# A change to a kernel

A Trainium2 kernel in raw Bass. Each change is traced through the code before it is run; then its result is given, and at the end why.

## The inputs

From the reference program:

~~~python
D_MODEL = 1024
BATCH = 1
SEQ = 1024
DEPTH = 1
DEC_BATCH = 8
DEC_SEQ = 1
PAST_LEN = 8192
PAGE_SIZE = 128
D_MIX = 2 * D_MODEL
D_SSD = D_MIX // 2
SSD_HEAD_DIM = 64
SSD_HEADS = D_SSD // SSD_HEAD_DIM
SSD_STATE = 128
SSD_GROUPS = 2
CONV_K = 4
SSD_CONV_DIM = D_SSD + 2 * SSD_GROUPS * SSD_STATE
D_MLSTM = D_MIX - D_SSD
MLSTM_HEADS = 4
MLSTM_DK = D_MLSTM // MLSTM_HEADS
MLSTM_DV = D_MLSTM // MLSTM_HEADS
CHUNK = 128
PEER_HEADS = 8
PEER_NKEYS = 128
PEER_EXPERTS = PEER_NKEYS * PEER_NKEYS
PEER_DKEY = 256
PEER_TOPK = 16
PEER_BLOCK = 256
ALPHA = (2.0 * DEPTH) ** 0.25
BETA = (8.0 * DEPTH) ** -0.25
LN_EPS = 1e-5
IN_SPLITS = (D_SSD, SSD_CONV_DIM, SSD_HEADS, D_MLSTM, D_MLSTM, D_MLSTM, MLSTM_HEADS, MLSTM_HEADS)
IN_COLS = sum(IN_SPLITS)
kernel_name = 'hybrid_ssd_mlstm_peer_step'
~~~

The reference program's inputs, by name, type and shape:

~~~text
x_prompt: float32 [1, 1024, 1024]
x_sample: float32 [8, 1, 1024]
state_ssd: float32 [1, 8, 16, 64, 128]
state_ssd_conv: float32 [1, 8, 3, 1536]
state_mlstm_c: float32 [1, 8, 4, 256, 256]
state_mlstm_n: float32 [1, 8, 4, 256]
state_mlstm_m: float32 [1, 8, 4]
state_mlstm_conv: float32 [1, 8, 3, 1024]
w_in: float32 [1, 1024, 5656]
conv_ssd_w: float32 [1, 4, 1536]
conv_ssd_b: float32 [1, 1536]
dt_bias: float32 [1, 16]
a_log: float32 [1, 16]
d_skip: float32 [1, 16]
ssd_norm_g: float32 [1, 1024]
conv_m_w: float32 [1, 4, 1024]
conv_m_b: float32 [1, 1024]
w_mq: float32 [1, 4, 256, 256]
w_mk: float32 [1, 4, 256, 256]
b_igate: float32 [1, 4]
b_fgate: float32 [1, 4]
mlstm_norm_g: float32 [1, 4, 256]
w_out: float32 [1, 2048, 1024]
ln1_g: float32 [1, 1024]
ln1_b: float32 [1, 1024]
peer_wq: float32 [1, 1024, 2048]
peer_keys: float32 [1, 8, 2, 128, 128]
peer_u: float32 [1, 16384, 1024]
peer_v: float32 [1, 16384, 1024]
ln2_g: float32 [1, 1024]
ln2_b: float32 [1, 1024]
~~~

## The kernel

This version passes the check below. Parts that the changes do not touch are left out, as marked.

~~~python
import concourse.bass as bass
from concourse import mybir
from concourse.alu_op_type import AluOpType as ALU
from contextlib import ExitStack
import numpy as np
P = 128
D = 1024
KD = D // P
SEQ = 1024
CH = 128
NCH = SEQ // CH
NSMP = 8
NTOK = SEQ + NSMP
NPAD = SEQ + CH
NH, HD, NST, NG = 16, 64, 128, 2
MH, DK = 4, 256
KT = DK // P
NCT = 20
BT0, CT0, UT0 = 8, 10, 12
PH, NK, TOPK = 8, 128, 16
NE = NK * NK
NHC = 2 * PH
TAPS = 4
TW = 512
NTB = 3 * D // TW
TN = NTOK // 3
# ... lines 27 to 30 left out
R_NACS, R_M, R_WLOG, R_DT, R_G, R_MT, NROW = 0, 16, 20, 24, 40, 44, 48
NB = 4
class Chain:
    def __init__(self, eng, sem, base=0, plain=None):
        self.eng, self.sem, self.base, self.plain, self.n = eng, sem, base, plain, 0
# ... lines 36 to 39 left out
    def link_plain(self, ins):
        self.link(ins)
        self.eng.sem_inc(self.plain, 1)
# ... lines 43 to 53 left out
def free(eng, sem, value):
    if not isinstance(value, int) or value > 0:
        eng.wait_ge(sem, value)
def build(nc, a, o):
    f32, f32r = mybir.dt.float32, mybir.dt.float32r
    ACT = mybir.ActivationFunctionType
    def dram(name, shape, dt=f32):
        return nc.dram_tensor(name, shape, dt).ap()
    cht_d = dram("cht_d", (NCH, P, NCT, CH))
    chs_d = dram("chs_d", (P, NCT, NSMP))
    tok_d = dram("tok_d", (6, NTOK, 512))
    rows_d = dram("rows_d", (NCH, NROW, CH))
    rows_s_d = dram("rows_s_d", (NROW, NSMP))
    wp_d = dram("wp_d", (NHC, P, KD, NK))
    mixt_d = dram("mixt_d", (NPAD // CH, P, 16, CH))
    bc_d = dram("bc_d", (NSMP, 4, P))
    top = ExitStack()
    with top:
        phase_sems = []
        def sem(name):
            phase_sems.append(nc.alloc_semaphore(name=name))
            return phase_sems[-1]
        def end_phase():
            nc.clear_and_free_semaphores(phase_sems)
            nc.all_engine_barrier()
            phase_sems.clear()
        PB = top.enter_context(nc.psum_tensor("PB", [P, 8, 512], f32))
# ... lines 81 to 89 stand in the diff
                wtk1 = [sbt(f"wtk{part}1", [P, KD, TW], f32r) for part in "hl"]
                stg = [sbt(f"stg{i}", [P, TW]) for i in range(6)]
                smp, ssum = sbt("smp", [NSMP, 4, TW]), sbt("ssum", [NSMP, TW])
                wqt1 = sbt("wqt1", [P, D])
            wch = [[sb(f"wch{part}{i}", [P, KD, P], f32r) for part in "hl"] for i in range(2)]
            wcr = [sb(f"wcr{i}", [P, KD, P]) for i in range(2)]
            xp = [sb(f"xp{i}", [P, TAPS - 1 + SEQ]) for i in range(2)]
            dtr = sb("dtr", [NH, NTOK])
            ir = sb("ir", [MH, NTOK])
            fr = sb("fr", [MH, NTOK])
            t1 = sb("t1", [NH, NTOK])
            t2_all, mrun_all = sb("t2", [P, NTOK]), sb("mrun", [P, NTOK])
# ... lines 102 to 112 stand in the diff
            zros = sb("zros", [16, CH])
            mcar = sb("mcar", [MH, NCH + 1])
            m0s = sb("m0s", [MH, NSMP])
            ea = sb("ea", [NH, 1])
            wqt = [sb("wqt0", [P, D]), wqt1]
            kyt = [sb(f"kyt{i}", [P, NK]) for i in range(2)]
            xsm = sb("xsm", [P, KD, NSMP])
            xst = [wtr[:, :, :].rearrange("p k n -> p (k n)")[:, n * NTOK:(n + 1) * NTOK] for n in range(3)] + [c[:, :] for c in cv]
            xst += [t2_all[:, :], mrun_all[:, :]]
            NX = len(xst)
            wrp = [w[:, :, 0:P] for w in wtk[0]]
            wrow = wqt[0][:, :].rearrange("p (k n) -> p k n", k=KD)
            wps = [c[:, 0:KD * NK] for c in cv]
# ... lines 126 to 131 left out
            s_th, s_tp = ([sem(f"tok_weights_{what}{i}") for i in range(2)] for what in ("high_part", "split"))
# ... lines 133 to 138 left out
            s_st = [sem(f"chan_stored{i}") for i in range(2)]
# ... lines 140 to 142 left out
            s_tm = [sem(f"tok_product{i}") for i in range(6)]
# ... lines 144 to 148 left out
            s_ps = [sem(f"wp_stored{i}") for i in range(4)]
# ... lines 150 to 153 left out
            s_sm, s_su, s_sf = ([sem(f"smp_{what}{i}") for i in range(2)] for what in ("parts", "summed", "done"))
            s_id0, s_id = sem("ident_zeroed"), sem("ident_ready")
            with nc.Block() as block:
                @block.sync
                def _(sp):
# ... lines 159 to 161 left out
                    for k in range(KD):
                        free(sp, s_xl, k - NX + 1)
                        sp.dma_start(xst[k % NX], a["x_t"][:, k, :]).then_inc(s_x[k % NX], 16)
                    sp.dma_start(xsm[:, :, :], a["x_t"][:, :, SEQ:NTOK]).then_inc(s_xs, 16)
                    sp.dma_start(gb[:, :], a["gate_b"]).then_inc(s_gb, 16)
                    sp.dma_start(m0s[:, :], a["m_state"]).then_inc(s_gb, 16)
                    def tok_load(j):
                        if j:
                            sp.wait_ge(s_tp[(j - 1) % 2], (j + 1) // 2)
                            sp.wait_ge(s_sm[(j - 1) % 2], (j + 1) // 2)
                        sp.dma_start(wtr[:, :, :], a["w_tok"][j, :, :, :]).then_inc(s_tw[j % 2], 16)
                    sp.wait_ge(s_xl, KD)
                    tok_load(0)
                    for i in range(NCT // 2):
                        if i + 1 < NCT // 2:
# ... lines 177 to 190 left out
                            sp.wait_ge(s_rs, 16 * 14)
                        if n < 2:
                            free(sp, s_pm[n + 2], j)
                        else:
                            sp.wait_ge(s_pm[n - 2], j + 1)
                        sp.dma_start(wqt[q][:, :], a["wq_t"][4 * j + n, :, :]).then_inc(s_pw[n], 16)
                        sp.dma_start(kyt[q][:, :], a["keys_t"][4 * j + n, :, :]).then_inc(s_pw[n], 16)
                    for j in range(NTB):
                        for n in range(4):
                            if n == 2 and j + 1 < NTB:
# ... lines 201 to 206 stand in the diff
                        return (xs[0], ws[0]), (xs[0], ws[1]), (xs[1], ws[0])
                    pe.wait_ge(s_rp, 1)
                    def row_terms(k, low):
                        for part in range(3):
                            for u, (x, w) in enumerate(terms((xh, xl), wrp)):
                                if (u == 2) == low:
                                    last = nc.tensor.matmul(PB[:, 5 + part, 0:TN], w[:, k, :], x[:, k, part * TN:(part + 1) * TN],
                                                            start=k == 0 and u == 0, stop=k == KD - 1 and u == 2)
                        return last
                    for k in range(KD + 1):
                        if k < KD:
# ... lines 218 to 223 left out
                    for i in steps(pe, NCT // 2):
                        for q in range(2):
# ... lines 226 to 229 left out
                            for part in range(3):
                                for k in range(KD):
                                    for u, (x, w) in enumerate(terms((xh, xl), wch[q])):
                                        last = nc.tensor.matmul(PB[:, 3 * q + part, 0:TN], w[:, k, :], x[:, k, part * TN:(part + 1) * TN],
                                                                start=k == 0 and u == 0, stop=k == KD - 1 and u == 2)
                            last.then_inc(s_mm[q], 1)
                    def w_product(i, n):
# ... lines 237 to 242 left out
                        for k in range(KD):
                            last = nc.tensor.matmul(two(6)[:, k * NK:(k + 1) * NK], wqt[q][:, k * P:(k + 1) * P],
# ... lines 245 to 247 left out
                    for i in range(NTB // 2):
                        for u in range(18):
                            q, t, b = u // 9, (u - 1) % 9, u % 6
                            if i == 0 and u % 3 == 0 and u < 6:
                                pe.wait_ge(s_ev[u // 3], NCT // 2)
                            if t == NCH:
                                pe.wait_ge(s_tp[q], i + 1)
                            free(pe, s_te[b], 3 * i + u // 6)
                            if t < NCH:
                                for k in range(KD):
                                    for v, (x, w) in enumerate(terms((xh, xl), wtk[q])):
                                        last = nc.tensor.matmul(PB[:, b, 0:TW], x[:, k, t * CH:(t + 1) * CH], w[:, k, :],
                                                                start=k == 0 and v == 0, stop=k == KD - 1 and v == 2)
                            else:
                                for k in range(0, KD, 4):
                                    for g in range(4):
                                        last = nc.tensor.matmul(PB[32 * g:32 * g + NSMP, b, 0:TW], xsm[:, k + g, :], wtr[:, k + g, :],
                                                                start=k == 0, stop=k == KD - 4, tile_position=(0, 32 * g))
                            last.then_inc(s_tm[b], 1)
                            if u % 9 in (2, 4, 6, 8) and 2 * i + q < NHC // 4:
                                w_product(2 * i + q, u % 9 // 2 - 1)
                @block.scalar
                def _(act):
                    for k in range(KD):
# ... lines 272 to 274 left out
                    for dst, lo in ((dtr, 0), (ir, 32), (fr, 64)):
                        last = nc.scalar.copy(dst[:, :].rearrange("p (a n) -> p a n", a=3), PB[lo:lo + dst.shape[0], 5:8, 0:TN])
# ... lines 277 to 285 left out
                    for i in steps(act, NCT // 2):
                        for q in range(2):
# ... lines 288 to 298 left out
                            nc.scalar.activation(cv[q][:, :], cv[q][:, :], ACT.Silu).then_inc(s_si[q], 1)
                            act.wait_ge(s_si[q], i + 1)
                            act.dma_start(cht_d[:, :, bass.ds(2 * i + q, 1), :].rearrange("c p a t -> p (c a) t"),
                                          cv[q][:, 0:SEQ].rearrange("p (c t) -> p c t", t=CH)).then_inc(s_st[q], 16)
                            act.dma_start(chs_d[:, bass.ds(2 * i + q, 1), :].rearrange("p a t -> p (a t)"), cv[q][:, SEQ:NTOK]).then_inc(s_st[q], 16)
                    act.wait_ge(s_rr, 1)
                    for src, r, n in ((nacs, R_NACS, NH), (mrun, R_M, MH), (wlog, R_WLOG, MH),
                                      (dtr, R_DT, NH), (ir, R_G, MH), (mt, R_MT, MH)):
                        act.dma_start(rows_d[:, r:r + n, :].rearrange("c r t -> r c t"), src[0:n, 0:SEQ].rearrange("r (c t) -> r c t", t=CH)).then_inc(s_rs, 16)
                        act.dma_start(rows_s_d[r:r + n, :], src[0:n, SEQ:NTOK]).then_inc(s_rs, 16)
                    act.dma_start(o["p_m"], mcar[:, NCH:NCH + 1]).then_inc(s_rs, 16)
                    act.dma_start(o["s_m"], mt[:, SEQ:NTOK]).then_inc(s_rs, 16)
                    def w_store(i, n):
                        q = n % 2
                        act.wait_ge(s_pm[n], i + 1)
                        if i == 0 and n < 2:
                            act.wait_ge(s_st[q], 32 * NCT // 2)
                        if n < 2:
                            free(act, s_ps[n + 2], 16 * i)
                        else:
                            act.wait_ge(s_ps[n - 2], 16 * (i + 1))
                        nc.scalar.copy(wps[q], two(6)).then_inc(s_pe[n], 1)
                        act.wait_ge(s_pe[n], i + 1)
                        act.dma_start(wp_d[bass.ds(4 * i + n, 1), :, :, :].rearrange("a p k n -> p (a k) n"),
                                      wps[q].rearrange("p (k n) -> p k n", k=KD)).then_inc(s_ps[n], 16)
                    def tok_out(i, u, n, b):
                        t = (u - 1) % 9
                        act.dma_start(tok_d[2 * i + u // 9, t * CH:t * CH + n, :], stg[b][0:n, :]).then_inc(s_ts[b], 16)
                    act.wait_ge(s_rs, 16 * 14)
                    for q in range(2):
                        act.wait_ge(s_cs[q], 32 * NCT // 2)
                    for i, func in enumerate((ACT.Silu, ACT.Copy, ACT.Sigmoid)):
                        for u in range(18):
                            q, t, b = u // 9, (u - 1) % 9, u % 6
                            act.wait_ge(s_tm[b], 3 * i + u // 6 + 1)
                            free(act, s_ts[b], 16 * (3 * i + u // 6))
                            if t < NCH:
                                nc.scalar.activation(stg[b][:, :], PB[:, b, 0:TW], func).then_inc(s_te[b], 1)
                                act.wait_ge(s_te[b], 3 * i + u // 6 + 1)
                                tok_out(i, u, CH, b)
                            else:
                                for g in range(4):
                                    last = nc.scalar.copy(smp[:, g, :], PB[32 * g:32 * g + NSMP, b, 0:TW])
                                last.then_inc(s_sm[q], 1)
                                act.wait_ge(s_sm[q], i + 1)
                                act.sem_inc(s_te[b], 1)
# ... lines 345 to 351 left out
                    for q in range(2):
                        act.wait_ge(s_st[q], 32 * NCT // 2)
                        act.wait_ge(s_cs[q], 32 * NCT // 2)
                    for n in range(4):
                        act.wait_ge(s_ps[n], 16 * NHC // 4)
                    for b in range(6):
                        act.wait_ge(s_ts[b], 16 * 3 * NTB // 2)
                @block.gpsimd
                def _(pool):
                    nc.gpsimd.memset(ident[:, :], 0.0).then_inc(s_id0, 1)
# ... lines 362 to 365 left out
                    def split(parts, src, half, done, n):
                        pool.sem_inc(s_go, 1)
                        nc.gpsimd.tensor_copy(parts[0][:, :, :], src).then_inc(half, 1)
                        pool.wait_ge(half, n)
# ... lines 370 to 372 left out
                    for i in steps(pool, NCT // 2):
                        for q in range(2):
                            pool.wait_ge(s_w[q], 16 * (i + 1))
                            free(pool, s_mm[q], i)
                            if isinstance(i, int) and q:
                                pool.wait_ge(s_xl, KD)
                            split(wch[q], wcr[q][:, :, :], s_ch[q], s_cp[q], i + 1)
                    for i in range(NTB // 2):
                        for q in range(2):
                            pool.wait_ge(s_tw[q], 16 * (i + 1))
                            if (i, q) == (0, 1):
                                for n in range(2):
                                    pool.wait_ge(s_mm[n], NCT // 2)
                                    pool.wait_ge(s_cv[n], NCT // 2)
                                    pool.wait_ge(s_cs[n], 32 * NCT // 2)
                            free(pool, s_tm[(2, 5)[q]], 3 * i - 1 + q)
                            split(wtk[q], wtr[:, :, :], s_th[q], s_tp[q], i + 1)
                @block.vector
                def _(dve):
# ... lines 392 to 398 left out
                    for k in range(KD):
# ... lines 400 to 403 left out
                    nc.vector.tensor_scalar(dtr[:, :], dtr[:, :], gb[0:NH, 0:1], None, ALU.add)
# ... lines 405 to 408 left out
                    def sums():
# ... lines 410 to 413 left out
                        for c in range(NCH):
                            s = slice(c * CH, (c + 1) * CH)
                            nc.vector.tensor_tensor_scan(nacs[:, s], ones[0:NH, :], t2[:, s], 0.0, ALU.mult, ALU.add)
                            nc.vector.tensor_tensor_scan(bcs[:, s], ones[0:MH, :], fr[:, s], 0.0, ALU.mult, ALU.add)
                        nc.vector.tensor_copy(nacs[:, SEQ:NTOK], t2[:, SEQ:NTOK])
                        ch.link(nc.vector.tensor_copy(bcs[:, SEQ:NTOK], fr[:, SEQ:NTOK]))
                    def maxima():
# ... lines 421 to 427 left out
                        s = slice(SEQ, NTOK)
# ... lines 429 to 431 left out
                    for i in steps(dve, NCT // 2):
                        cc = Chain(dve, s_e1, 6 * i)
                        for q in range(2):
                            dve.wait_ge(s_ev[q], i + 1)
                            dve.wait_ge(s_cw[q], 32 * (i + 1))
                            free(dve, s_st[q], 32 * i)
                            for tap in range(TAPS):
                                w = cw[q][:, tap:tap + 1]
                                for out, src in ((cv[q][:, 0:SEQ], xp[q][:, tap:tap + SEQ]),
                                                 (cv[q][:, SEQ:NTOK], xps[q][:, tap, :])):
# ... lines 442 to 447 left out
                            last.then_inc(s_cv[q], 1)
                            if isinstance(i, int):
                                (sums, maxima)[q]()
                    for i in steps(dve, NTB // 2):
                        for q in range(2):
                            dve.wait_ge(s_sm[q], i + 1)
                            nc.vector.tensor_reduce(ssum[:, :], smp[:, :, :].rearrange("p g n -> p n g"), mybir.AxisListType.X, ALU.add).then_inc(s_su[q], 1)
        end_phase()
        s_wo = [nc.alloc_semaphore(name=f"w_out{n}") for n in range(4)]
        with ExitStack() as late:
# ... lines 458 to 470 stand in the diff
    V, S, G, T = nc.vector, nc.scalar, nc.gpsimd, nc.tensor
    B = NSMP
    def sb(name, shape, dt=f32):
        return ctx.enter_context(nc.sbuf_tensor(name, shape, dt))
    def sb2(name, shape):
        return [sb(f"{name}{q}", shape) for q in range(2)]
    wmq, wmk = sb("wmq", [P, MH, KT, DK]), sb("wmk", [P, MH, KT, DK])
    rb = sb("rb", [P, R_DT, CH])
    vb0, cs0, st0, bb0 = sb("vb0", [P, D]), sb("cs0", [P, MH * KT, DK]), sb("st0", [P, 8, NST]), sb("bb0", [P, 4 * P])
    cht = sb("cht", [P, NCT, CH])
    qT, kT = sb("qT", [P, MH * KT, CH]), sb("kT", [P, MH * KT, CH])
    L = sb("L", [P, NH + MH, CH])
    def heads(ap, n):
        return ap.rearrange("p (h n) -> p h n", n=n)
    def wide(ap, n):
        return ap.unsqueeze(2).to_broadcast([ap.shape[0], ap.shape[1], n])
    gs, gm, dsk = sb("gs", [P, D]), sb("gm", [P, D]), sb("dsk", [P, NH])
    maskp, onec = sb("maskp", [P, CH]), sb("onec", [P, 1])
    zo = sb("zo", [P, 4, 512])
    v1 = sb("v1", [P, MH, DK + 1])
    rows = sb("rows", [NROW, CH])
    cols = sb2("cols", [P, NROW])
    e_ea, e_wi, e_em = sb2("e_ea", [P, NH]), sb2("e_wi", [P, MH]), sb2("e_em", [P, MH])
    e_hd, e_wo = sb2("e_hd", [P, NH]), sb2("e_wo", [P, MH])
    e_de, e_ws = sb2("e_de", [P, NH]), sb2("e_ws", [P, MH])
# ... lines 496 to 498 left out
    hT, cst, nst = sb("hT", [P, D]), sb("cst", [P, MH * KT, DK + 1]), sb("nst", [P, MH * KT])
    ysb, yst, sq, og = (sb(n, [P, D]) for n in ("ysb", "yst", "sq", "og"))
    nx, num = sb("nx", [P, MH, DK + 1]), sb("num", [P, MH, DK + 1])
# ... lines 502 to 504 left out
    chs = sb("chs", [P, NCT, B])
    rsb = sb("rsb", [P, NROW, B])
    dts, dsc = sb("dts", [P, 8, B]), sb("dsc", [P, 8])
    scl = sb("scl", [P, 36, B])
    nas, wos, ks, dxt, qs = (scl[:, lo:hi, :] for lo, hi in ((0, 8), (8, 12), (12, 20), (20, 28), (28, 36)))
# ... lines 510 to 512 left out
    cs, vb = [cs0, sb("cs1", [P, MH * KT, DK])], [vb0, sb("vb1", [P, D])]
    t3, t4 = sb("t3s", [P, 8, NST]), sb("t4s", [P, MH * KT, DK])
    ns, pr, red = sb("ns", [P, 8, B]), sb("pr", [P, 8, B]), sb("red", [P, 8])
    ysc, ych = sb("ysc", [P, 8, B]), sb("ych", [P, 8, B])
    nrow = sb("nrow", [P, DK])
    e_ems, den_s = sb("e_ems", [B, MH]), sb("den_s", [B, 8])
    z_s, o_s, y_s, num_s = dx[0:B, :], xdt[0:B, :], xtok[0:B, :], yst[0:B, :]
    num_d = nc.dram_tensor("num_d", (B, D), f32).ap()
    s = {n: sem("scan_" + n) for n in (
        "w wqk setup mask rows ch rb v zo pe_a pe_b pe_bk act_k pe_kk pe_st pe_tr pe_y pe_ys pe_hn pe_ni pe_nx pe_c1 pe_c2 "
        "act_xt act_small act_l act_qk act_l2 act_mt act_nx pool_l pool_arg pool_xdec pool_dx pool_hs pool_og "
        "dve_xdt dve_kw dve_mm dve_att dve_y dve_ys dve_h dve_num dve_var act_ln act_rs dve_c1 dve_c2 dve_mix "
        "outs stored passed pad mt0").split()}
    ss = {n: sem("smp_" + n) for n in (
        "ld zo bct bcc bcd qk qkc exp arg nst cur decay outer st_new red c_new summed num numc num_out num_in den end").split()}
# ... lines 528 to 535 left out
    def masked_rows(pool, i):
        pool.wait_ge(s["rb"], 16 * (i + 1))
        free(pool, s["pe_ni"], i)
        G.tensor_tensor(L[:, :, :], rb[:, 0:NH + MH, :],
                        maskp[:, :].unsqueeze(1).to_broadcast([P, NH + MH, CH]), ALU.add).then_inc(s["pool_l"], 1)
    def head_out(dve, ch, r, em, n, y, num, qn, den, og, meanwhile=None):
        for h in range(MH):
            V.bn_stats(stt[0:r, h, :], num[:, h, 0:DK])
# ... lines 544 to 556 left out
        for h in range(MH):
            last = V.tensor_scalar(num[:, h, 0:DK], num[:, h, 0:DK],
# ... lines 559 to 562 left out
        V.tensor_tensor(heads(mix[0:r, D:2 * D], DK), num[:, :, 0:DK], heads(og, DK), ALU.mult).then_inc(s["dve_mix"], 1)
# ... lines 564 to 568 left out
    def mix_transposes(pe, r, n):
        pe.wait_ge(s["dve_mix"], n + 1)
        for j in range(16):
            last = T.transpose(PB[:, 4 + j // 4, (j % 4) * CH:(j % 4) * CH + r], mix[0:r, j * P:(j + 1) * P], ident[0:r, 0:r])
        last.then_inc(s["pe_tr"], 1)
    def mix_store(act, r, n):
# ... lines 575 to 582 left out
        act.dma_start(mixt_d[n], mixT[:, :, :]).then_inc(s["stored"], 16)
    def sample_stores(eng, n):
        eng.wait_ge(ss["numc"], n + 1)
        for h in range(MH):
            eng.dma_start(num_d[n:n + 1, h * DK:(h + 1) * DK], nrow[32 * h + n:32 * h + n + 1, :]).then_inc(ss["num_out"], 16)
# ... lines 588 to 590 left out
        eng.dma_start(o["s_ssd"][bass.ds(n, 1)].rearrange("b (j p) n -> p (b j) n", p=P), st[n % 2][:, :, :]).then_inc(s_out[n % 2], 16)
    def by_head(ap):
        return ap.rearrange("p (h k) b -> p h k b", k=KT)
    def groups(ap):
        return ap.rearrange("p (g r) n -> p g r n", g=NG)
    with nc.Block() as block:
        @block.sync
        def _(sp):
            for i, q in pairs():
                free(sp, s["pe_a"], i)
                sp.dma_start(rows[:, :], rows_d[i]).then_inc(s["rows"], 16)
# ... lines 602 to 615 stand in the diff
                free(sp, s["pe_c2"], i)
# ... lines 617 to 622 stand in the diff
                sp.dma_start(st[q][:, :, :], a["ssd_state"][bass.ds(i, 1)].rearrange("b (j p) n -> p (b j) n", p=P)).then_inc(s_in[q], 16)
                sp.dma_start(bb[q][:, :], bc_d[bass.ds(i, 1)].rearrange("b a n -> (b a n)").partition_broadcast(P)).then_inc(s_in[q], 16)
                sp.dma_start(cs[q][:, :, :], a["c_state"][bass.ds(i, 1)].rearrange("b (j p) v -> p (b j) v", p=P)).then_inc(s_in[q], 16)
                sp.dma_start(vb[q][:, :].rearrange("p (j n) -> p j n", j=2),
                             tok_d[2:4, bass.ds(i + SEQ, 1), :].rearrange("j b n -> (j b) n").partition_broadcast(P)).then_inc(s_in[q], 16)
                free(sp, s["dve_mix"], i)
                sp.sem_inc(s["passed"], 1)
                for j in (0, 4):
                    sp.dma_start(zo[:, j // 2:j // 2 + 2, :], tok_d[j:j + 2, bass.ds(i * CH, CH), :].rearrange("j t n -> t j n")).then_inc(s["zo"], 16)
            def late_w_out(n):
                sp.dma_start(wo[:, 4 * n:4 * n + 4, :], a["w_out"][:, 4 * n:4 * n + 4, :]).then_inc(s_wo[n], 16)
# ... lines 634 to 643 left out
            for dst, j in ((z_s, 0), (o_s, 4)):
                sp.dma_start(dst.rearrange("p (j n) -> p j n", j=2),
                             tok_d[j:j + 2, SEQ:NTOK, :].rearrange("j t n -> t j n")).then_inc(ss["zo"], 16)
            sp.wait_ge(s["pe_ys"], NCH)
# ... lines 648 to 654 left out
            sp.dma_start(mt0[:, :, :], mixt_d[0, :, 0:12, :]).then_inc(s["mt0"], 16)
            sp.wait_ge(s["mt0"], 16)
            sp.wait_ge(s_wo[3], 16)
        @block.tensor
        def _(pe):
            def sample_start():
                pe.wait_ge(ss["ld"], 16 * 9)
                for g in range(4):
                    last = T.transpose(PB[0:B, 6, g * P:(g + 1) * P], chs[:, BT0 + g, :], ident[:, :])
                last.then_inc(ss["bct"], 1)
                for w, bank in ((wmq, 4), (wmk, 5)):
                    for h in range(MH):
                        for e in range(KT):
                            for k in range(KT):
                                last = T.matmul(PB[:, bank, (h * KT + e) * B:(h * KT + e + 1) * B], w[:, h, k, e * P:(e + 1) * P],
                                                chs[:, UT0 + h * KT + k, :], start=k == 0, stop=k == KT - 1)
                last.then_inc(ss["qk"], 1)
                pe.wait_ge(ss["qkc"], 1)
            def sample_num(n):
                pe.wait_ge(ss["c_new"], n + 1)
                for e in range(2):
                    for k in range(KT):
                        for h in range(MH):
# ... lines 678 to 684 stand in the diff
                pe.sem_inc(s["passed"], 1)
                T.transpose(PB[:, 2, 256:256 + NROW], rows[:, :], ident[0:NROW, 0:NROW])
                pe.wait_ge(s["ch"], 16 * (i + 1))
                for g in range(NG):
                    T.transpose(PB[:, 2, g * NST:(g + 1) * NST], cht[:, BT0 + g, :], ident[:, :])
                for g in range(NG):
                    T.matmul(PB[:, 3, g * CH:(g + 1) * CH], cht[:, BT0 + g, :], cht[:, CT0 + g, :], start=True, stop=True)
                for j in range(8):
                    last = T.transpose(two(0)[:, j * P:(j + 1) * P], cht[:, j, :], ident[:, :])
# ... lines 694 to 699 stand in the diff
                        for e in range(KT):
                            for k in range(KT):
                                last = T.matmul(two(b)[:, (h * KT + e) * CH:(h * KT + e + 1) * CH],
                                                w[:, h, k, e * P:(e + 1) * P], cht[:, UT0 + h * KT + k, :],
                                                start=k == 0, stop=k == KT - 1)
                    last.then_inc(s[done], 1)
                pe.wait_ge(s["act_k"], i + 1)
                pe.sem_inc(s["passed"], 1)
                for j in range(MH * KT):
                    last = T.transpose(two(0)[:, j * P:(j + 1) * P], kT[:, j, :], ident[:, :])
                last.then_inc(s["pe_kk"], 1)
                pe.wait_ge(s["act_qk"], i + 1)
                for h in range(MH):
                    for k in range(KT):
                        last = T.matmul(PB[:, 2, h * CH:(h + 1) * CH], kT[:, h * KT + k, :], qT[:, h * KT + k, :],
                                        start=k == 0, stop=k == KT - 1)
# ... lines 716 to 722 left out
                for h in range(NH):
                    last = T.matmul(two(0)[:, h * HD:(h + 1) * HD], L[:, h, :], xdt[:, h * HD:(h + 1) * HD], start=True, stop=True)
# ... lines 725 to 727 left out
                for g in range(NG):
                    last = T.matmul(PB[:, 4 + g, :], cht[:, CT0 + g, :], hT[:, g * 512:(g + 1) * 512], start=True, stop=True)
                last.then_inc(s["pe_ys"], 1)
# ... lines 731 to 739 left out
                for h in range(MH):
                    for k in range(KT):
                        last = T.matmul(PB[:, h, 0:DK + 1], qT[:, h * KT + k, :], cst[:, h * KT + k, :], start=k == 0, stop=k == KT - 1)
# ... lines 743 to 746 left out
                for h in range(MH):
                    last = T.matmul(PB[:, 4 + h, 0:DK + 1], L[:, NH + h, :], v1[:, h, :], start=True, stop=True)
                last.then_inc(s["pe_ni"], 1)
                pe.wait_ge(s["act_nx"], i + 1)
                for j in range(4):
                    last = T.matmul(PB[:, j, 0:DK + 1], kw[:, j * P:(j + 1) * P], v1[:, j // KT, :], start=True, stop=True)
                last.then_inc(s["pe_c1"], 1)
                pe.wait_ge(s["dve_num"], i + 1)
                for j in range(4, 8):
                    last = T.matmul(PB[:, j, 0:DK + 1], kw[:, j * P:(j + 1) * P], v1[:, j // KT, :], start=True, stop=True)
# ... lines 757 to 761 left out
            for h in range(MH):
                for k in range(KT):
                    T.matmul(PB[0:B, 0, h:h + 1], pr[:, h * KT + k, :], onec[:, :], start=k == 0, stop=k == KT - 1)
            for j in range(8):
                T.matmul(two(4)[0:B, j * P:(j + 1) * P], ysc[:, j, :], ident[:, :], start=True, stop=False)
                last = T.matmul(two(4)[0:B, j * P:(j + 1) * P], ych[:, j, :], ident[:, :], start=False, stop=True)
            last.then_inc(ss["den"], 1)
            def first_mix(j):
                if j % 4 == 0:
                    pe.wait_ge(s_wo[j // 4], 16)
                for h in range(2):
                    T.matmul(PB[:, 2 + h, :], mt0[:, j, :], wo[:, j, h * 512:(h + 1) * 512], start=j == 0, stop=False)
            pe.wait_ge(s["mt0"], 16)
            pe.wait_ge(ss["numc"], NCH)
            for j in range(3):
                first_mix(j)
            pe.wait_ge(ss["end"], 1)
            mix_transposes(pe, P, NCH - 1)
            for j in range(3, 9):
                first_mix(j)
            pe.wait_ge(s["act_mt"], NCH)
            mix_transposes(pe, B, NCH)
            for j in range(9, 12):
                first_mix(j)
# ... lines 786 to 801 stand in the diff
                S.copy(bcsb[:, :], PB[0:B, 6, :]).then_inc(ss["bcc"], 1)
                act.wait_ge(ss["bcc"], 1)
                act.dma_start(bc_d.rearrange("b a n -> b (a n)"), bcsb[:, :]).then_inc(ss["bcd"], 16)
                S.activation(nas, nas, ACT.Exp, scale=-1.0)
                S.activation(wos, rsb[:, R_WLOG:R_WLOG + MH, :], ACT.Exp)
                S.activation(e_ems[:, :], e_ems[:, :], ACT.Exp, scale=-1.0)
                act.wait_ge(ss["arg"], 1)
                S.activation(wss[:, :, :], wss[:, :, :], ACT.Exp).then_inc(ss["exp"], 1)
                act.wait_ge(ss["qk"], 1)
                S.copy(qs.rearrange("p a b -> p (a b)"), PB[:, 4, 0:64])
                S.activation(ks.rearrange("p a b -> p (a b)"), PB[:, 5, 0:64], ACT.Copy, scale=DK ** -0.5).then_inc(ss["qkc"], 1)
            def sample_out(n):
                act.wait_ge(ss["num"], n + 1)
                free(act, ss["num_out"], 64 * n)
                S.copy(nrow[:, :], PB[:, 2, 0:DK]).then_inc(ss["numc"], 1)
# ... lines 817 to 819 left out
            act.wait_ge(s["setup"], 1)
            for i, q in pairs():
# ... lines 822 to 827 left out
                S.copy(xtok[:, :], two(0)).then_inc(s["act_xt"], 1)
                act.wait_ge(s["act_xt"], i + 1)
                act.wait_ge(s["rb"], 16 * (i + 1))
                S.activation(e_ea[q][:, :], cols[q][:, R_NACS:R_NACS + NH], ACT.Exp, scale=-1.0)
                S.activation(e_wi[q][:, :], cols[q][:, R_WLOG:R_WLOG + MH], ACT.Exp)
                S.activation(e_em[q][:, :], cols[q][:, R_MT:R_MT + MH], ACT.Exp, scale=-1.0)
                S.activation(e_hd[q][:, :], rb[:, R_NACS:R_NACS + NH, CH - 1], ACT.Exp, scale=-1.0)
                S.activation(e_wo[q][:, :], rb[:, R_WLOG:R_WLOG + MH, CH - 1], ACT.Exp)
# ... lines 836 to 841 left out
                for h in range(NH):
                    if h == 2:
                        act.wait_ge(s["pe_bk"], i + 1)
                        free(act, s["pe_st"], i)
                        S.activation(kT[:, :, :].rearrange("p a n -> p (a n)"), two(6), ACT.Copy, scale=DK ** -0.5).then_inc(s["act_k"], 1)
                    if h == 10:
                        act.wait_ge(s["pe_b"], i + 1)
                        free(act, s["pe_nx"], i)
                        S.copy(qT[:, :, :].rearrange("p a n -> p (a n)"), two(4)).then_inc(s["act_qk"], 1)
                    last = S.activation(L[:, h, :], L[:, h, :], ACT.Exp, scale=-1.0, bias=cols[q][:, R_NACS + h:R_NACS + h + 1])
                last.then_inc(s["act_l"], 1)
                for h in range(MH):
                    last = S.activation(L[:, NH + h, :], L[:, NH + h, :], ACT.Exp, scale=-1.0, bias=cols[q][:, R_G + h:R_G + h + 1])
# ... lines 855 to 867 left out
                for h in range(MH):
                    if h == 2:
                        act.wait_ge(s["pe_nx"], i + 1)
                        free(act, s["dve_num"], i)
                        for g in range(MH):
                            last = S.activation(nx[:, g, :], PB[:, g, 0:DK + 1], ACT.Copy, scale=e_wi[q][:, g:g + 1])
# ... lines 874 to 888 left out
            S.copy(y_s, two(4)[0:B, :]).then_inc(ss["end"], 1)
            act.wait_ge(s["dve_c2"], NCH)
            S.copy(nst[:, :].unsqueeze(2), cst[:, :, DK:DK + 1]).then_inc(ss["nst"], 1)
            act.dma_start(o["p_ssd"], hT[:, :]).then_inc(s["outs"], 16)
            act.dma_start(o["p_c"], cst[:, :, 0:DK]).then_inc(s["outs"], 16)
            act.wait_ge(ss["nst"], 1)
            act.dma_start(o["p_n"], nst[:, :]).then_inc(s["outs"], 16)
            act.dma_start(o["s_n"], ns[:, :, :]).then_inc(s["outs"], 16)
# ... lines 897 to 904 left out
        def _(pool):
# ... lines 906 to 910 left out
            for i, q in pairs():
# ... lines 912 to 914 left out
                G.tensor_tensor(e_ws[q][:, :], cols[q][:, R_G:R_G + MH], rb[:, R_M:R_M + MH, CH - 1], ALU.subtract).then_inc(s["pool_arg"], 1)
                if i == 0:
                    pool.wait_ge(s["w"], 48)
                    pool.wait_ge(s["setup"], 1)
                pool.wait_ge(s["dve_xdt"], i + 1)
                free(pool, s["dve_y"], i)
                G.tensor_tensor(heads(dx[:, :], HD), heads(xtok[:, :], HD), wide(dsk[:, :], HD), ALU.mult).then_inc(s["pool_dx"], 1)
                pool.wait_ge(s["act_small"], i + 1)
                free(pool, s["pe_hn"], i)
                G.tensor_tensor(heads(xdec[:, :], HD), heads(xdt[:, :], HD), wide(e_de[q][:, :], HD), ALU.mult).then_inc(s["pool_xdec"], 1)
# ... lines 925 to 927 left out
                pool.wait_ge(s["pe_ys"], i + 1)
                G.tensor_tensor(heads(hT[:, :], HD), heads(hT[:, :], HD), wide(e_hd[q][:, :], HD), ALU.mult).then_inc(s["pool_hs"], 1)
# ... lines 930 to 932 left out
        def _(dve):
# ... lines 934 to 936 left out
            V.memset(v1[:, :, DK:DK + 1], 1.0).then_inc(s["setup"], 1)
            dve.wait_ge(s["setup"], 1)
            cp = Chain(dve, c_p, 0, s["passed"])
            def sample_start():
                dve.wait_ge(ss["ld"], 16 * 9)
                V.tensor_tensor(wss[:, :, :], rsb[:, R_G:R_G + MH, :], rsb[:, R_M:R_M + MH, :], ALU.subtract).then_inc(ss["arg"], 1)
# ... lines 943 to 949 left out
                V.tensor_tensor(pr[:, :, :], ns[:, :, :], qs, ALU.mult).then_inc(ss["cur"], 1)
# ... lines 951 to 960 left out
            for i, q in pairs():
# ... lines 962 to 965 left out
                V.tensor_tensor(heads(xdt[:, :], HD), heads(xtok[:, :], HD), wide(cols[q][:, R_DT:R_DT + NH], HD), ALU.mult).then_inc(s["dve_xdt"], 1)
                dve.wait_ge(s["act_small"], i + 1)
                dve.wait_ge(s["pe_kk"], i + 1)
                V.tensor_tensor(heads(kw[:, :], DK), heads(two(0), DK), wide(e_ws[q][:, :], DK), ALU.mult).then_inc(s["dve_kw"], 1)
# ... lines 970 to 976 left out
                V.tensor_tensor(L[:, NH:NH + MH, :], L[:, NH:NH + MH, :], heads(PB[:, 2, :], CH), ALU.mult).then_inc(s["dve_att"], 1)
# ... lines 978 to 989 left out
                V.tensor_tensor(ysb[:, :], two(0), dx[:, :], ALU.add).then_inc(s["dve_y"], 1)
                dve.wait_ge(s["pe_ys"], i + 1)
                V.tensor_tensor(heads(yst[:, :], HD), heads(two(4), HD), wide(e_ea[q][:, :], HD), ALU.mult).then_inc(s["dve_ys"], 1)
                dve.wait_ge(s["pool_hs"], i + 1)
                dve.wait_ge(s["pe_hn"], i + 1)
                V.tensor_tensor(hT[:, :], hT[:, :], two(6), ALU.add).then_inc(s["dve_h"], 1)
# ... lines 996 to 1001 left out
                V.tensor_tensor(num[:, :, :], PB[:, 4:8, 0:DK + 1], nx[:, :, :], ALU.add).then_inc(s["dve_num"], 1)
# ... lines 1003 to 1024 left out
def build_peer(nc, a, o, L_):
# ... lines 1026 to 1028 left out
    PB, ident, two, sem, wo, s_wo = (L_[k] for k in ("PB", "ident", "two", "sem", "wo", "s_wo"))
    mixt_d, wp_d = (L_[k] for k in ("mixt_d", "wp_d"))
# ... lines 1031 to 1045 left out
    def dram(name, shape, dt=f32):
# ... lines 1047 to 1075 left out
    with ExitStack() as ctx:
        def sb(name, shape, dt=f32):
            return ctx.enter_context(nc.sbuf_tensor(name, shape, dt))
        with ExitStack() as first:
            first.enter_context(nc.sbuf_tensor("wo_hold", [P, 16, D], f32))
            wp = first.enter_context(nc.sbuf_tensor("wp", [P, NHC, KD, NK], f32))
        with ExitStack() as second:
            def sb2(name, shape):
                return second.enter_context(nc.sbuf_tensor(name, shape, f32))
# ... lines 1085 to 1169 left out
        with nc.Block() as block:
            @block.sync
            def _(sp):
                def load_mt(p, g):
                    m = 4 * p + g - 3
                    free(sp, s["mixg"], m - 1)
                    sp.dma_start(mt[:, m % 2, :, :],
                                 mixt_d[ORDER[p], :, 4 * g:4 * g + 4, :]).then_inc(s_mt[m % 2], 16)
# ... lines 1178 to 1183 left out
                def wide(dst, name, done):
                    sp.dma_start(dst, a[name].partition_broadcast(P)).then_inc(done, 16)
# ... lines 1186 to 1192 left out
                def load_first_gixv(part):
                    sp.wait_ge(s["ix0"], part + 1)
                    free(sp, s_gixv[0], 64 * part)
                    for e in range(2):
                        for g in range(2):
                            sp.dma_start(gixv[0][64 * e:64 * e + 64, 64 * g + 16 * part:64 * g + 16 * part + 16],
                                         gixu[0][64 * g:64 * g + 64, 64 * e + 16 * part:64 * e + 16 * part + 16]).then_inc(s_gixv[0], 16)
# ... lines 1200 to 1239 left out
                def load_xs(n):
                    sp.dma_start(x1s[n % len(x1s)], x1_d[SEQ + n, :].partition_broadcast(P)).then_inc(s_xs[n % len(x1s)], 16)
# ... lines 1242 to 1344 left out
            def _(pool):
# ... lines 1346 to 1355 left out
                def gather_v(v):
# ... lines 1357 to 1363 left out
                    pool.sem_inc(s["passed"], 1)
                    at = 64 * e + 8 * h + m
                    gather(vbf[:, v % NB, :], "peer_v", (gixv if v < PE_ROWS else gixu)[n][:, at:at + 1], s_v[v % NB])
                for t in range(SLOTS):
# ... lines 1368 to 1376 left out
                    pool.sem_inc(s["passed"], 1)
# ... lines 1378 to 1390 left out
                for b in range(NSMP):
# ... lines 1392 to 1395 left out
                    pool.sem_inc(s["passed"], 1)
                    gather((vbf if b < NB else ub)[:, b % NB, :], "peer_v", ixs[:, b:b + 1], s_vs[b])
            @block.vector
            def _(dve):
                ch = Chain(dve, c_p, 0, s["passed"])
                def norm1(p, step):
                    if step == 0:
                        dve.wait_ge(s["mixg"], 4 * p + 1)
                        dve.wait_ge(s["xr"], 16 * (p + 1))
                        V.scalar_tensor_tensor(x1[:, :], x1[:, :], ALPHA, two(2), ALU.mult, ALU.add).then_inc(s["stt"], 1)
# ... lines 1406 to 1426 left out
                def past(n):
                    dve.wait_ge(c_p, n)
                    dve.sem_inc(s["passed"], 1)
# ... lines 1430 to 1532 left out
                def add_sums(r):
                    dve.wait_ge(s["pv"], min((r + 1) * CH, PE_ROWS) // 2)
                    if r < 2:
                        V.scalar_tensor_tensor(acc[r], x1g[r], ALPHA, two(0), ALU.mult, ALU.add).then_inc(s["ysum"], 1)
                    else:
                        V.tensor_tensor(acc[r], acc[r], two(0), ALU.add).then_inc(s["ysum"], 1)
# ... lines 1539 to 1693 left out
            def _(act):
# ... lines 1695 to 1705 left out
                def evac_x1(p):
# ... lines 1707 to 1710 left out
                    S.copy(x1T[:, :, :].rearrange("p k t -> p (k t)"), two(6)).then_inc(s["x1tc"], 1)
                def exp(p, part):
                    nh = 4 if p else 2
                    hs = slice(nh * part, nh * part + nh)
                    act.wait_ge(s["top0"], parts_before(p) + part + 1)
# ... lines 1716 to 1849 left out
                act.dma_start(o["y"][SEQ:NTOK, :], x1[0:NSMP, :]).then_inc(s["stored"], 16)
                act.wait_ge(s["stored"], 16 * (NCH + 1))
            @block.tensor
            def _(pe):
# ... lines 1854 to 1863 left out
                def transposes(p):
                    pe.wait_ge(s["x1"], p + 1)
                    free(pe, s["scc"], 4 * p)
                    pe.sem_inc(s["passed"], 1)
# ... lines 1868 to 1880 left out
                def block_transposes(b, x):
# ... lines 1882 to 1886 left out
                    pe.sem_inc(s["passed"], 1)
# ... lines 1888 to 1914 left out
                pe.wait_ge(s_wo[3], 16)
# ... lines 1916 to 1924 left out
                for t in range(SD):
# ... lines 1926 to 1960 left out
                    if t in (243, 244, 245):
# ... lines 1962 to 1967 left out
                        pe.sem_inc(s["passed"], 1)
# ... lines 1969 to 1982 left out
                    if t == 314:
                        pe.wait_ge(s["pick"], NP - 1)
                        pe.wait_ge(s["scc"], 4 * NP)
                        pe.sem_inc(s["passed"], 1)
                        T.transpose(PB[:, 7, 0:NSMP], exf[0:NSMP, :, :].rearrange("p h k -> p (h k)"), ident[0:NSMP, 0:NSMP])
                        T.transpose(PB[:, 7, NSMP:2 * NSMP], res[0:NSMP, 2, :, :].rearrange("p h k -> p (h k)"), ident[0:NSMP, 0:NSMP]).then_inc(s["tr"], 1)
# ... lines 1989 to 2064 left out
    for name, shape in outs.items():
# ... lines 2066 to 2081 left out
~~~

## The check

Each version is built for the chip and then run in the instruction-level simulator with its race detector on. The run must end, and the outputs must be finite and agree with the reference within bounds. A version can fail by a data race, a semaphore race, a deadlock, NaN or inf, wrong values, a read of memory that it has not written, or a refusal by the build. The simulator fills memory that was never written with NaN and refuses most reads of bytes that still belong to an earlier tile.

## Change 1, to the kernel above

~~~diff
--- before.py
+++ after.py
@@ -81,9 +81,20 @@
         ident = top.enter_context(nc.sbuf_tensor("ident", [P, P], f32))
         def two(b):
             return PB[:, b:b + 2, :].rearrange("p a n -> p (a n)")
+        s_pre = nc.alloc_semaphore(name="scan_preloaded")
         with ExitStack() as ctx:
             def sb(name, shape, dt=f32):
                 return ctx.enter_context(nc.sbuf_tensor(name, shape, dt))
+            with ExitStack() as early:
+                def sbe(name, shape):
+                    return early.enter_context(nc.sbuf_tensor(name, shape, f32))
+                wmq_e, wmk_e = sbe("wmq_e", [P, MH, KT, DK]), sbe("wmk_e", [P, MH, KT, DK])
+                rb_e = sbe("rb_e", [P, R_DT, CH])
+                sbe("states_hold", [P, 4608])
+                cht_e = sbe("cht_e", [P, NCT, CH])
+            wtk0 = [sb(f"wtk{part}0", [P, KD, TW], f32r) for part in "hl"]
+            wtr = sb("wtr", [P, KD, TW])
+            cv = [sb(f"cv{i}", [P, NTOK]) for i in range(2)]
             with ExitStack() as tok:
                 def sbt(name, shape, dt=f32):
                     return tok.enter_context(nc.sbuf_tensor(name, shape, dt))
@@ -102,11 +113,9 @@
             t2, mrun = t2_all[0:NH, :], mrun_all[0:MH, :]
             t3 = sb("t3", [MH, NTOK])
             xh, xl = (sb(n, [P, KD, NTOK], f32r) for n in ("xh", "xl"))
-            wtk = [[sb(f"wtk{part}0", [P, KD, TW], f32r) for part in "hl"], wtk1]
-            wtr = sb("wtr", [P, KD, TW])
+            wtk = [wtk0, wtk1]
             cw = [sb(f"cw{i}", [P, TAPS + 1]) for i in range(2)]
             xps = [sb(f"xps{i}", [P, TAPS, NSMP]) for i in range(2)]
-            cv = [sb(f"cv{i}", [P, NTOK]) for i in range(2)]
             gb = sb("gb", [16, 4])
             nacs, bcs, wlog, mt = t1, t3, fr, t2[0:MH, :]
             ones = sb("ones", [16, CH])
@@ -201,6 +210,18 @@
                                 tok_load(j + 1)
                             if j < NHC // 4:
                                 w_load(j, n)
+                    sp.wait_ge(s_tm[2], NTB // 2 * 3 - 1)
+                    sp.wait_ge(s_tp[1], NTB // 2)
+                    sp.wait_ge(s_sm[1], NTB // 2)
+                    for n in range(4):
+                        sp.wait_ge(s_ps[n], 16 * NHC // 4)
+                    for q in range(2):
+                        sp.wait_ge(s_st[q], 32 * NCT // 2)
+                    sp.dma_start(cht_e[:, :, :], cht_d[0]).then_inc(s_pre, 16)
+                    sp.dma_start(rb_e[:, :, :].rearrange("p r t -> p (r t)"),
+                                 rows_d[0, 0:R_DT, :].rearrange("r t -> (r t)").partition_broadcast(P)).then_inc(s_pre, 16)
+                    sp.dma_start(wmq_e[:, :, :, :], a["w_mq"]).then_inc(s_pre, 16)
+                    sp.dma_start(wmk_e[:, :, :, :], a["w_mk"]).then_inc(s_pre, 16)
                 @block.tensor
                 def _(pe):
                     def terms(xs, ws):
@@ -458,13 +479,13 @@
             wo = late.enter_context(nc.sbuf_tensor("wo", [P, 16, D], f32))
             mt0 = late.enter_context(nc.sbuf_tensor("mt0", [P, 12, CH], f32))
         with ExitStack() as ctx:
-            build_scan(nc, a, o, ctx, sem, PB, ident, two, wo, s_wo, mt0, cht_d, chs_d, tok_d, rows_d, rows_s_d, bc_d, mixt_d)
+            build_scan(nc, a, o, ctx, sem, PB, ident, two, wo, s_wo, s_pre, mt0, cht_d, chs_d, tok_d, rows_d, rows_s_d, bc_d, mixt_d)
         end_phase()
         build_peer(nc, a, o, locals())
 def pairs():
     for i in range(NCH):
         yield i, i % 2
-def build_scan(nc, a, o, ctx, sem, PB, ident, two, wo, s_wo, mt0, cht_d, chs_d, tok_d, rows_d, rows_s_d, bc_d, mixt_d):
+def build_scan(nc, a, o, ctx, sem, PB, ident, two, wo, s_wo, s_pre, mt0, cht_d, chs_d, tok_d, rows_d, rows_s_d, bc_d, mixt_d):
     f32 = mybir.dt.float32
     ACT = mybir.ActivationFunctionType
     AX = mybir.AxisListType.X
@@ -602,14 +623,18 @@
                 free(sp, s["pool_arg"], i)
                 free(sp, s["pool_l"], i)
                 free(sp, s["act_small"], i)
-                sp.dma_start(rb[:, :, :].rearrange("p r t -> p (r t)"), rows_d[i, 0:R_DT, :].rearrange("r t -> (r t)").partition_broadcast(P)).then_inc(s["rb"], 16)
-                free(sp, s["pe_ys"], i)
-                sp.dma_start(cht[:, :, :], cht_d[i]).then_inc(s["ch"], 16)
+                if i == 0:
+                    sp.wait_ge(s_pre, 64)
+                    sp.sem_inc(s["rb"], 16)
+                    sp.sem_inc(s["ch"], 16)
+                    sp.sem_inc(s["wqk"], 32)
+                else:
+                    sp.dma_start(rb[:, :, :].rearrange("p r t -> p (r t)"), rows_d[i, 0:R_DT, :].rearrange("r t -> (r t)").partition_broadcast(P)).then_inc(s["rb"], 16)
+                    free(sp, s["pe_ys"], i)
+                    sp.dma_start(cht[:, :, :], cht_d[i]).then_inc(s["ch"], 16)
                 if i >= 2:
                     sample_stores(sp, i - 2)
                 if i == 0:
-                    sp.dma_start(wmq[:, :, :, :], a["w_mq"]).then_inc(s["wqk"], 16)
-                    sp.dma_start(wmk[:, :, :, :], a["w_mk"]).then_inc(s["wqk"], 16)
                     sp.dma_start(gs[:, :], a["ssd_g"].partition_broadcast(P)).then_inc(s["w"], 16)
                     sp.dma_start(gm[:, :], a["mlstm_g"].partition_broadcast(P)).then_inc(s["w"], 16)
                     sp.dma_start(dsk[:, :], a["d_skip"].partition_broadcast(P)).then_inc(s["w"], 16)
@@ -617,6 +642,16 @@
                 for j in range(2):
                     sp.dma_start(v1[:, 2 * j:2 * j + 2, 0:DK], tok_d[2 + j, bass.ds(i * CH, CH), :].rearrange("t (h n) -> t h n", n=DK)).then_inc(s["v"], 16)
                 if i == 0:
+                    sp.dma_start(chs[:, :, :], chs_d[:, :, :]).then_inc(ss["ld"], 16)
+                    sp.dma_start(rsb[:, :, :], rows_s_d.partition_broadcast(P)).then_inc(ss["ld"], 16)
+                    for half in range(2):
+                        for dst, r in ((nas, R_NACS), (dts[:, :, :], R_DT)):
+                            sp.dma_start(dst[half * HD:(half + 1) * HD, :, :],
+                                          rows_s_d[r:r + NH, :].rearrange("(j two) b -> two j b", two=2)[half].partition_broadcast(HD)).then_inc(ss["ld"], 16)
+                    sp.dma_start(ns[:, :, :], a["n_state"]).then_inc(ss["ld"], 16)
+                    sp.dma_start(dsc[:, :], a["d_skip_ch"]).then_inc(ss["ld"], 16)
+                    sp.dma_start(e_ems[:, :], rows_s_d[R_MT:R_MT + MH, :].rearrange("h b -> b h"),
+                                  allow_slow_non_contiguous=True).then_inc(ss["ld"], 16)
                     sp.wait_ge(ss["bcd"], 16)
                 free(sp, s_out[q], 16 * (i - q))
                 free(sp, ss["red"], i - 1)
@@ -678,7 +713,6 @@
                             last = T.matmul(PB[32 * h:32 * h + B, 2, e * P:(e + 1) * P], qs[:, h * KT + k, :],
                                             cs[n % 2][:, h * KT + k, e * P:(e + 1) * P], start=k == 0, stop=k == KT - 1, tile_position=(0, 32 * h))
                 last.then_inc(ss["num"], 1)
-            pe.wait_ge(s["setup"], 1)
             for i, q in pairs():
                 free(pe, s["dve_c1"], i)
                 pe.wait_ge(s["rows"], 16 * (i + 1))
@@ -694,6 +728,7 @@
                 last.then_inc(s["pe_a"], 1)
                 free(pe, s["dve_c2"], i)
                 if i == 0:
+                    pe.wait_ge(s["setup"], 1)
                     pe.wait_ge(s["wqk"], 32)
                 for w, b, done in ((wmk, 6, "pe_bk"), (wmq, 4, "pe_b")):
                     for h in range(MH):
@@ -786,16 +821,6 @@
         @block.scalar
         def _(act):
             S.preload_act_table_set("natural_log_exp_and_others")
-            act.dma_start(chs[:, :, :], chs_d[:, :, :]).then_inc(ss["ld"], 16)
-            act.dma_start(rsb[:, :, :], rows_s_d.partition_broadcast(P)).then_inc(ss["ld"], 16)
-            for half in range(2):
-                for dst, r in ((nas, R_NACS), (dts[:, :, :], R_DT)):
-                    act.dma_start(dst[half * HD:(half + 1) * HD, :, :],
-                                  rows_s_d[r:r + NH, :].rearrange("(j two) b -> two j b", two=2)[half].partition_broadcast(HD)).then_inc(ss["ld"], 16)
-            act.dma_start(ns[:, :, :], a["n_state"]).then_inc(ss["ld"], 16)
-            act.dma_start(dsc[:, :], a["d_skip_ch"]).then_inc(ss["ld"], 16)
-            act.dma_start(e_ems[:, :], rows_s_d[R_MT:R_MT + MH, :].rearrange("h b -> b h"),
-                          allow_slow_non_contiguous=True).then_inc(ss["ld"], 16)
             def sample_start():
                 act.wait_ge(ss["ld"], 16 * 9)
                 act.wait_ge(ss["bct"], 1)
~~~

### Trace

1. Hunks in order.
   - H1: new semaphore `s_pre`. An `early` stack of placeholders (`wmq_e`, `wmk_e`, `rb_e`, `states_hold`, `cht_e`) is released. Then `wtk0`, `wtr`, `cv` are allocated in front of the `tok` overlay.
   - H2: the old allocations of `wtk[0]`, `wtr`, `cv` go.
   - H3: at the end of phase 1, SP waits on `s_tm[2]`, `s_tp[1]`, `s_sm[1]`, `s_ps`, `s_st`, then issues four DMAs on `s_pre`.
   - H4: `s_pre` is passed to `build_scan`.
   - H5: at i=0 SP waits `s_pre` 64 and increments `rb`, `ch`, `wqk` by hand. The four loads go.
   - H6: nine sample loads on `ss["ld"]` are now issued by SP.
   - H7, H8: PE's `setup` wait moves behind the first transposes.
   - H9: the nine loads leave the scalar queue.

2. Do the placeholders sit where the scan's tensors will sit? Bytes per partition after `ident`: `wmq_e` 4·2·256·4 = 8192, at 0. `wmk_e` is at 8192. `rb_e` 24·128·4 = 12288, at 16384. `states_hold` 4608·4 = 18432, at 28672. `cht_e` 20·128·4 = 10240, at 47104, ending at 57344. In the scan: `wmq`, `wmk`, `rb`, then `vb0` 4096 + `cs0` 8192 + `st0` 4096 + `bb0` 2048 = 18432, then `cht`. The addresses match. `wo` and `mt0` belong to `late`, which closes before `ctx` opens, so the scan starts right after `ident` too.

3. Which phase 1 tensors lie under the prefetch? `wtk0` 2·16384 = 32768 covers 0..32768, `wtr` 32768..49152, `cv0` 4128 to 53280, `cv1` to 57408. The targets end at 57344, so nothing beyond `cv` is touched. `wmq_e`, `wmk_e` and `rb_e` lie in `wtk0`; `cht_e` spans the end of `wtr` and the two `cv`.

4. Does the reordering change space or the overlay? `tok` and `wch..t3` still start at one common base, 57408 higher, and the removed tensors amount to exactly those 57408 bytes. The relation of `wtk1`, `stg`, `smp`, `wqt1` to `wch`, `xp` and the row tensors is unchanged, and the peak does not grow. `xst`, `wrp` and `wps` use `wtr`, `wtk[0]` and `cv`, all defined earlier.

5. Is `wtk0` free at the wait? NTB = 6, so the value is 3·3−1 = 8. `s_tm[2]` is incremented at u = 2, 8, 14, three per i. In i=2, u=8 gives count 3·2+1+1 = 8, and u=8 is the last product with q=0 (t=7). The ninth increment, u=14, uses `wtk[1]`. The skill page on TensorE says matmuls start and complete in program order, so count 8 also covers the earlier reads of `wtk[0]`, including those through `wrp`. Pool's writes precede PE's reads through `s_tp[0]`.

6. Is `wtr` free? Its last readers are Pool's split (i=2, q=1) and PE's sample matmul at u=9. `s_tp[1]` ≥ 3 closes the split. The sample product increments `s_tm[3]`; ACT waits for it, copies, and increments `s_sm[1]` to 3. SP waits `s_sm[1]` ≥ 3. There is no later `tok_load`, since j+1 < 6 fails.

7. Is `cv` free? Channel output is stored by two DMAs of 16 per i on `s_st[q]`, ten trips: 320, and SP waits 32·20//2 = 320. Afterwards `wps` aliases `cv`: ACT copies, then stores with `s_ps[n]`, four times 16 = 64. SP waits 16·16//4 = 64 for each n. All these are full totals, so partial DMA counts cannot satisfy them early.

8. Are the DRAM sources complete? `cht_d[0]` is written by the `s_st` stores. `rows_d` is written by 6 of the 14 stores on `s_rs` (12 plus 2). ACT waits `s_rs` 224 before its token loop, and its third `s_sm[1]` increment comes later, so SP is behind them. `w_mq` and `w_mk` are inputs.

9. Can the new SP waits hang? They depend on PE, Pool and ACT work for which every SP load was already issued. None of those engines needs anything later from SP in phase 1.

10. The four DMAs may still fly across `end_phase()`. Is that harmful? `s_pre` is not in `phase_sems`, so it is not cleared. In the scan, SP issues the only printed early writes into this region, and it passes `sp.wait_ge(s_pre, 64)` first; 4·16 = 64 is the full sum. Printed setup work (`v1`) lies elsewhere. DVE lines 934 to 936 are left out.

11. Do consumers see that order? ACT and Pool wait `rb` 16, PE waits `ch` 16 and `wqk` 32. All three reach these values only by SP's increments, executed after its `s_pre` wait. At i=1 the `rb` DMA adds 16 for 32; it is issued after SP's own increment and after `pool_arg`, `pool_l`, `act_small`. For `ch`, `pe_ys` ≥ 1 precedes. Nothing else can meet trip 0's waits. The skill page on DMA advises one dedicated semaphore that is 0 at first DMA use; here `rb` and `ch` stand at 16 by then. The totals remain multiples of 16, and the stated danger, two DMAs in flight filling one count, does not arise because each next load waits for consumers. A builder check on this is not shown, so a small doubt remains.

12. Bytes written as `wmq_e` are read as `wmq`. Is that a stale-owner read? These are raw addresses, and the base kernel already writes and reads `wtk1` and `wo` after their stacks have closed. The bytes are physically written before the read.

13. Moved sample loads: `chs`, `rsb`, 2·2 halves, `ns`, `dsc`, `e_ems` = 9, and consumers wait 144. Is there a cycle with `sp.wait_ge(ss["bcd"], 16)`? The loads stand before that wait, behind i=0 steps that do not block except on `s_pre`. PE's `bct` and ACT's `bcc` then follow. The `zo` loads remain behind that wait as before. Sources `chs_d` and `rows_s_d` were finished in phase 1 (ACT waits `s_st` and `s_rs`), with a barrier between. SP and ACT are both HWDGE issuers; the plain strided copies carry over.

14. PE without the first `setup` wait: before the moved wait it runs transposes of `rows` and `cht`, and matmuls of `cht`, into banks 0 to 3, using `ident` from phase 1. Printed setup content is the `v1` memset, read much later. `hT`, `cst`, `onec` are also used only after the moved wait. Whether hidden setup lines touch PSUM or `rows` cannot be seen.

15. `s_pre` stays allocated for the whole kernel, one semaphore more. The total cannot be formed from printed lines.

16. Weighing: addresses match to the byte, and every former user of the overlaid bytes is closed by a wait. The riskiest access is `wmq_e`/`rb_e` written over `wtk0` while PE works on the last q=1 block; `sp.wait_ge(s_tm[2], NTB // 2 * 3 - 1)` closes it with 8. Left over are hand increments on DMA semaphores and hidden setup lines. The forecast is a pass.

Verdict before the run: it passes the check (chance of passing: 82 in 100).

### Result

The version read memory that it had not written, or went out of bounds.

~~~text
RuntimeError: Attempt to read data for sbuf tensor cht (id: 68) accessed memory that's potentially conflicting with
  - cht_e (line 90, 
~~~

## Trying a fix

The message says that a read of `cht` met bytes which the simulator still attributes to `cht_e`; it is cut after "line 90". In trip 0, `sp.dma_start(cht_e[:, :, :], cht_d[0])` fills bytes 47104 to 57344 after `ident`. The change drops the i=0 load into `cht`, so PE's first transposes read through a tensor that was never written. Step 12 allowed this because `wtk1` and `wo` outlive their stacks, but those are written and read through one handle. Equal addresses do not transfer ownership. `wmq`, `wmk` and `rb` have the same slip against `wmq_e`, `wmk_e` and `rb_e`. The scan must use the early handles and reserve their places with unused tensors, as `wo_hold` does; loading `cht` again would undo the prefetch.

~~~diff
--- before.py
+++ after.py
@@ -480,5 +480,5 @@
             mt0 = late.enter_context(nc.sbuf_tensor("mt0", [P, 12, CH], f32))
         with ExitStack() as ctx:
-            build_scan(nc, a, o, ctx, sem, PB, ident, two, wo, s_wo, s_pre, mt0, cht_d, chs_d, tok_d, rows_d, rows_s_d, bc_d, mixt_d)
+            build_scan(nc, a, o, ctx, sem, PB, ident, two, wo, s_wo, s_pre, (wmq_e, wmk_e, rb_e, cht_e), mt0, cht_d, chs_d, tok_d, rows_d, rows_s_d, bc_d, mixt_d)
         end_phase()
         build_peer(nc, a, o, locals())
@@ -486,5 +486,5 @@
     for i in range(NCH):
         yield i, i % 2
-def build_scan(nc, a, o, ctx, sem, PB, ident, two, wo, s_wo, s_pre, mt0, cht_d, chs_d, tok_d, rows_d, rows_s_d, bc_d, mixt_d):
+def build_scan(nc, a, o, ctx, sem, PB, ident, two, wo, s_wo, s_pre, preloaded, mt0, cht_d, chs_d, tok_d, rows_d, rows_s_d, bc_d, mixt_d):
     f32 = mybir.dt.float32
     ACT = mybir.ActivationFunctionType
@@ -496,8 +496,10 @@
     def sb2(name, shape):
         return [sb(f"{name}{q}", shape) for q in range(2)]
-    wmq, wmk = sb("wmq", [P, MH, KT, DK]), sb("wmk", [P, MH, KT, DK])
-    rb = sb("rb", [P, R_DT, CH])
+    wmq, wmk, rb, cht = preloaded
+    for name in ("wmq_hold", "wmk_hold"):
+        sb(name, [P, MH, KT, DK])
+    sb("rb_hold", [P, R_DT, CH])
     vb0, cs0, st0, bb0 = sb("vb0", [P, D]), sb("cs0", [P, MH * KT, DK]), sb("st0", [P, 8, NST]), sb("bb0", [P, 4 * P])
-    cht = sb("cht", [P, NCT, CH])
+    sb("cht_hold", [P, NCT, CH])
     qT, kT = sb("qT", [P, MH * KT, CH]), sb("kT", [P, MH * KT, CH])
     L = sb("L", [P, NH + MH, CH])
~~~

Each prefetched buffer is now written and read through one handle, in trip 0 and in the later loads. The four hold tensors have the old shapes in the old order, so every address and the space total stay as they were. No wait or count changes. The remaining risk is a second fault behind the first: the hand increments on `rb`, `ch` and `wqk`, or left-out setup lines that the moved `setup` wait no longer covers. A pass is more likely. Chance of passing: 82 in 100.

The patched version passed the check.

The pass confirms that one handle for each buffer satisfies the simulator; the patched version was not run on a chip. The patch moves no byte and adds no wait, so the program does the same as before and only the check is quiet. The prefetch stays whole. The cause's "PE's first transposes" is inexact: the first printed one reads `rows[:, :]`. The cause's "In trip 0" is wrong: SP issues the DMA into `cht_e` at the end of phase 1, before the scan's trip 0. No run tested the `wmq`, `wmk` and `rb` holds alone.

## Why change 1 failed

The deciding rule comes from the stated check: it refuses most reads of bytes that still belong to an earlier tile, and ownership goes by tensor, not by address. Before the change, the trip 0 loads wrote the scan's own tensors and so took the bytes over. SP waits for `s_pre` 64 before it releases the readers, so by the printed lines the chip would read the intended data: only the checker objects.

The trace in hindsight. Step 12 is where the forecast failed. It asked the right question, "Is that a stale-owner read?", and closed it with "The bytes are physically written before the read." It took the checker to follow addresses alone. One look at the argument list of `build_scan` would have shown the difference from its precedent: `wo` is passed in, the preloaded tensors are not.

Step 2's address sum and step 5's count of 8 hold on recount, but they show only that the addresses match and that PE has finished with `wtk0`. The small doubt in step 11 about hand increments did not come true: the patched version keeps them and passes.

To carry over. Where tensors share addresses, as with a preload into a placeholder, check that each read goes through the tensor that wrote the bytes. Equal addresses and a correct semaphore wait do not satisfy a simulator that tracks which tensor owns the bytes.
